# A change to a kernel

A Trainium2 kernel in Tile. Each change is traced through the code before it is run; then its result is given, and at the end why.

## The inputs

From the reference program:

~~~python
D_MODEL = 1024
BATCH = 1
SEQ = 1024
DEPTH = 2
CHUNK = 64
N_MIXERS = 2
EPS = 1e-6
RET_HEADS = 4
RET_QK_DIM = D_MODEL // RET_HEADS
RET_V_DIM = 2 * D_MODEL // RET_HEADS
RET_QK_WIDTH = RET_HEADS * RET_QK_DIM
RET_WIDTH = RET_HEADS * RET_V_DIM
ROPE_BASE = 10000.0
ATT_HEADS = 16
ATT_HEAD_DIM = 2 * D_MODEL // ATT_HEADS
ATT_WIDTH = ATT_HEADS * ATT_HEAD_DIM
LEFT_CHUNKS = 8
BAND = (LEFT_CHUNKS + 1) * CHUNK
MAX_REL = 2 * CHUNK
N_RET_LAYERS = (DEPTH + 1) // 2
N_ATT_LAYERS = DEPTH // 2
DEPTH_2 = 1
POOL_WINDOWS = (2, 4, 8, 16)
POOL_WIDTH = D_MODEL // 2
POOL_GROUP = POOL_WIDTH // len(POOL_WINDOWS)
N_HEADS = 8
QK_NOPE = 64
QK_ROPE = 32
QK_HEAD = QK_NOPE + QK_ROPE
V_HEAD = 64
ATTN_WIDTH = N_HEADS * V_HEAD
Q_LORA = D_MODEL // 4
KV_LORA = D_MODEL // 8
MIX_WIDTH = POOL_WIDTH + ATTN_WIDTH
IN_SPLITS = (POOL_WIDTH, POOL_WIDTH, Q_LORA, KV_LORA, QK_ROPE, ATTN_WIDTH)
IN_WIDTH = sum(IN_SPLITS)
ROPE_THETA = 10000.0
Q_BLOCK = 128
def setup_inputs(seed=0):
    out = dict(first_inputs(seed))
    for name, value in second_inputs(seed + 1).items():
        if name != "x":
            out[name + "_2"] = value
    return out
def setup_inputs(seed=0):
    import zlib
    import numpy as np
    out = dict(_drawn_inputs(seed))
    spreads = {}
    factors = {'att_q_g': 8.0,
     'att_k_g': 8.0,
     'att_rel_bias': 2.772,
     'ada_b_2': 6.256,
     'norm_g_2': 6.959,
     'pool_scale_2': 8.0,
     'g_q_lat_2': 8.0,
     'w_uq_2': 5.587,
     'g_kv_lat_2': 8.0,
     'g_qnorm_2': 8.0,
     'g_knorm_2': 8.0}
    for name, (base, spread) in spreads.items():
        noise = np.random.default_rng([zlib.crc32(name.encode()), seed]).standard_normal(out[name].shape)
        drawn = base * np.exp(spread * noise) if base else spread * noise
        out[name] = __import__('jax').numpy.asarray(drawn.astype(out[name].dtype))
    for name, factor in factors.items():
        out[name] = (out[name] * factor).astype(out[name].dtype)
    return out
~~~

## The kernel

This version passes the check below. Parts that the changes do not touch are left out, as marked.

~~~python
import math
from contextlib import ExitStack
import numpy as np
import concourse.bass as bass
import concourse.tile as tile
from concourse import mybir
from concourse.masks import make_identity
from concourse._compat import with_exitstack
F32 = mybir.dt.float32
F32R = mybir.dt.float32r
I32 = mybir.dt.int32
AF = mybir.ActivationFunctionType
ALU = mybir.AluOpType
AX = mybir.AxisListType
DRAM = bass.MemoryType.DRAM
PSUM = bass.MemoryType.PSUM
P = 128
S = 1024
D = 1024
NT = S // P
KB = D // P
EPS = 1e-6
BIG = 1e30
TWO_PI = 2.0 * math.pi
MAGIC = 12582912.0
_INS = ["x", "c", "positions", "norm_g", "ada_w", "ada_b", "ret_w_in", "ret_gn_g", "ret_w_out", "att_w_in",
# ... lines 27 to 29 left out
def _split_const(v, bits, n):
    parts = []
    for _ in range(n - 1):
        e = math.floor(math.log2(abs(v)))
        q = 2.0 ** (e - bits + 1)
        part = math.floor(v / q) * q
        parts.append(part)
        v -= part
    parts.append(float(np.float32(v)))
    return parts
PI_PARTS = _split_const(TWO_PI, 8, 4)
def _shape_consts():
    gam = 1.0 - 2.0 ** (-5.0 - np.arange(4, dtype=np.float64))
    j = np.arange(P)[:, None]
    i = np.arange(P)[None, :]
    dec = np.zeros((4, P, 3, P), np.float32)
    for h in range(4):
# ... lines 47 to 54 left out
    edge = np.ones((4, 16), np.float32)
    for gi, w in enumerate((2, 4, 8, 16)):
        for t in range(8):
            lo, hi = max(t - w // 2, 0), t + (w - w // 2)
            edge[gi, t] = w / (hi - lo)
            tt = S - 8 + t
            lo, hi = tt - w // 2, min(tt + (w - w // 2), S)
            edge[gi, 8 + t] = w / (hi - lo)
    return {"k_dec": dec, "k_inv0": inv0, "k_inv2": inv2, "k_edge": edge.reshape(1, 64)}
_CONSTS = _shape_consts()
GAMMA = [1.0 - 2.0 ** (-5.0 - h) for h in range(4)]
@with_exitstack
def trio_kernel(ctx: ExitStack, tc: tile.TileContext, a: dict, out: bass.AP):
    nc = tc.nc
    uid = [0]
    def nm(s):
        uid[0] += 1
        return f"{s}_{uid[0]}"
    hp = ctx.enter_context(tc.tile_pool(name="hp", bufs=16))
    gp = ctx.enter_context(tc.tile_pool(name="gp", bufs=1))
    pst = {}
    dp = ctx.enter_context(tc.tile_pool(name="dp", bufs=1, space=DRAM))
    PS_MAIN = {"pj": 3, "ot": 1, "b1": 2, "b2": 1}
    PS_ATT = {"ot": 1, "b1": 3, "b2": 2}
    def open_psum(cfg):
        g = tc.tile_pool(name=nm("ps"), bufs=1, space=PSUM, reuse_waits="tile")
        pst["guard"], pst["ps"], pst["cfg"] = g, g.__enter__(), cfg
    def close_psum():
        pst["guard"].__exit__(None, None, None)
    def bank(tag="pj"):
        return pst["ps"].tile([P, 512], F32, tag=tag, name=nm(tag), bufs=pst["cfg"][tag])
    def bank2():
        return pst["ps"].tile([P, 2, 512], F32, tag="b2", name=nm("b2"), bufs=pst["cfg"]["b2"])
    open_psum(PS_MAIN)
    def f5(cols=512):
        return gp.tile([P, 512], F32, tag="f5", name=nm("f5"), bufs=6)[:, :cols]
    def col(n, name):
        return gp.tile([P, n], F32, tag=name, name=nm(name))
    def small(n, tag="sml"):
        return gp.tile([P, n], F32, tag=tag, name=nm(tag), bufs=8)
    ident = gp.tile([P, P], F32, tag="ident", name="ident")
    make_identity(nc, ident)
    ones = gp.tile([P, P], F32, tag="ones", name="ones")
# ... lines 98 to 102 left out
    def tt(eng, o, i0, i1, op):
        eng.tensor_tensor(o, i0, i1, op=op)
    def sub_lo(eng, lo, src, hi):
        return eng.tensor_tensor(lo, src, hi.bitcast(F32), op=ALU.subtract)
    def rows_to_cols(dst, dram_rows, n, raw=False):
        r = gp.tile([32, P], F32, tag="rows", name=nm("rows"), bufs=2)
        nc.sync.dma_start(r[:n], dram_rows)
        ps = bank("b1")
        nc.tensor.transpose(ps[:, :n], r[:n, :], ident[:n, :n])
        nc.vector.tensor_copy(dst, ps[:, :n])
    def rstd_of(dst, ssq, inv_n, n):
        t = small(8)
        nc.gpsimd.tensor_scalar(t[:, :n], ssq, inv_n, EPS, op0=ALU.mult, op1=ALU.add)
        nc.gpsimd.tensor_tensor(dst, t[:, :n], nhalf[:, :n], op=ALU.pow)
    def stage(shape):
        return gp.tile(shape, F32, tag="wst", name=nm("wst"), bufs=2)
    def w_tile(shape):
        return (gp.tile(shape, F32R, tag="whi", name=nm("whi"), bufs=4),
                gp.tile(shape, F32R, tag="wlo", name=nm("wlo"), bufs=4))
    def split_w(st, shape, eng=None):
        hi, lo = w_tile(shape)
        nc.scalar.copy(hi, st)
        sub_lo(eng or nc.gpsimd, lo, st, hi)
        return hi, lo
    def load_w(src):
        for k0 in range(0, KB, 4):
            st = stage([P, 4, 256])
            dst = st if len(src.shape) == 3 else st.rearrange("p k (s n) -> p k s n", s=2)
            if len(src.shape) == 3:
                nc.sync.dma_start(dst, src[:, k0:k0 + 4])
            else:
                for s_ in range(2):
                    nc.sync.dma_start(dst[:, :, s_], src[:, k0:k0 + 4, s_])
            for k1 in range(0, 4, 2):
                yield k0 + k1, split_w(st[:, k1:k1 + 2, :], [P, 2, 256])
    def wcols(w, c0):
        return w.rearrange("(k p) n -> p k n", p=P)[:, :, c0:c0 + 256]
    def drain(g):
        for _ in g:
            pass
    def merge(ga, ta, gb, tb, rest=False):
        done_a = done_b = 0.0
        while True:
            first = done_a / ta <= done_b / tb
            c = next(ga if first else gb, None)
            if c is None:
                if not rest:
                    drain(gb if first else ga)
                return
            if first:
                done_a += c
            else:
                done_b += c
    def chain(*gens):
        for g in gens:
            yield from g
    def proj_t(hT, src, done):
        bg_slot()
        wt = list(load_w(src))
        for half in range(2):
            tk = slice(half * 512, half * 512 + 512)
            ps = [bank() for _ in range(2)]
            for k0, (hi, lo) in wt:
                for cb in range(2):
                    cs = slice(cb * P, cb * P + P)
                    for k in (k0, k0 + 1):
                        hh, hl = hT[k]
                        nc.tensor.matmul(ps[cb], hi[:, k - k0, cs], hh[:, tk], start=(k == 0), stop=False)
                        nc.tensor.matmul(ps[cb], hi[:, k - k0, cs], hl[:, tk], start=False, stop=False)
                        nc.tensor.matmul(ps[cb], lo[:, k - k0, cs], hh[:, tk], start=False, stop=(k == KB - 1))
                        yield 0.65
            done(half, ps)
    def proj_n(hT, src, done):
        bg_slot()
        wt = list(load_w(src))
        for th in range(2):
            ps = [bank().rearrange("p (t c) -> p t c", t=2) for _ in range(2)]
            for k0, (hi, lo) in wt:
                for t4 in range(4):
                    t = 4 * th + t4
                    tk = slice(t * P, t * P + P)
                    o = ps[t4 // 2][:, t4 % 2, :]
                    for k in (k0, k0 + 1):
                        hh, hl = hT[k]
                        nc.tensor.matmul(o, hh[:, tk], hi[:, k - k0, :], start=(k == 0 and t % 2 == 0), stop=False)
                        nc.tensor.matmul(o, hh[:, tk], lo[:, k - k0, :], start=False, stop=False)
                        nc.tensor.matmul(o, hl[:, tk], hi[:, k - k0, :], start=False,
                                         stop=(k == KB - 1 and t % 2 == 1))
                    yield 0.65
                    if k0 == KB - 2 and t % 2 == 1:
                        done(2 * th + t4 // 2, ps[t4 // 2])
    def silu_cols(c_ap, name):
        cc = col(8, name)
        rows_to_cols(cc, c_ap.rearrange("o (k p) -> (o k) p", p=P), 8)
        th = small(8)
        nc.scalar.activation(th, cc, AF.Tanh, scale=0.5)
        cs = col(8, name + "s")
        nc.vector.scalar_tensor_tensor(cs, th, 1.0, cc, op0=ALU.add, op1=ALU.mult)
        nc.vector.tensor_scalar(cs, cs, 0.5, None, op0=ALU.mult)
        return cs
    def ada_chunk(cs, w, b, c0, alloc=None, eng=None):
        acc = gp.tile([P, 512], F32, tag="acc", name=nm("acc"), bufs=2)
        src = w.rearrange("(k p) n -> p k n", p=P)
        for k2 in range(4):
            st = alloc() if alloc else gp.tile([P, 2, 512], F32, tag="ast", name=nm("ast"), bufs=1)
            (eng or nc.sync).dma_start(st, src[:, 2 * k2:2 * k2 + 2, c0:c0 + 512])
            for i in range(2):
                k = 2 * k2 + i
                if k == 0:
                    nc.vector.tensor_scalar(acc, st[:, 0, :], cs[:, 0:1], None, op0=ALU.mult)
                else:
                    nc.vector.scalar_tensor_tensor(acc, st[:, i, :], cs[:, k:k + 1], acc, op0=ALU.mult, op1=ALU.add)
        br = (alloc() if alloc else gp.tile([P, 2, 512], F32, tag="ast", name=nm("ast"), bufs=1))[0:1, 0, :]
# ... lines 216 to 218 left out
    def ada_cols(acc):
        ps = bank("b1")
        for i in range(4):
            nc.tensor.matmul(ps[:, i:i + 1], acc[:, i * P:i * P + P], ones[:, 0:1], start=True, stop=True)
        return ps
    mods = {}
    def ada_prep(l, c_ap, g_ap):
        mods[l] = dict(cs=silu_cols(c_ap, f"c{l}"), A=col(8, f"A{l}"), B=col(8, f"B{l}"), ng=col(8, f"ng{l}"))
        rows_to_cols(mods[l]["ng"], g_ap.rearrange("o (k p) -> (o k) p", p=P), 8)
    def ada_col_steps(l, w, b, alloc=None, eng=None):
        m = mods[l]
        for c in range(2):
            sl = slice(4 * c, 4 * c + 4)
            acc = ada_chunk(m["cs"], w, b, 1024 + 512 * c, alloc, eng)
            yield
            ps = ada_cols(acc)
            nc.vector.scalar_tensor_tensor(m["A"][:, sl], ps[:, :4], 1.0, m["ng"][:, sl], op0=ALU.add, op1=ALU.mult)
            acc = ada_chunk(m["cs"], w, b, 512 * c, alloc, eng)
            yield
            ps = ada_cols(acc)
            nc.vector.tensor_copy(m["B"][:, sl], ps[:, :4])
    def ada_gate_steps(l, w, b, gscale=1.0):
        g = gp.tile([P, D], F32, tag="gate", name=nm("gate"))
        mods[l]["gate"] = g
        for c in range(2):
            acc = ada_chunk(mods[l]["cs"], w, b, 2048 + 512 * c)
            yield
            ps = bank("b1")
            nc.tensor.matmul(ps, ones, acc, start=True, stop=True)
            nc.scalar.activation(g[:, 512 * c:512 * c + 512], ps, AF.Copy, scale=gscale)
    bg = []
    bg_n = [0]
    def bg_slot():
        bg_n[0] += 1
        if bg_n[0] % 3 == 0:
            while bg:
                try:
                    next(bg[0])
                    break
                except StopIteration:
                    bg.pop(0)
    def bg_flush():
        while bg:
            for _ in bg.pop(0):
                pass
    def alloc_hT():
        return [(hp.tile([P, S], F32R, tag="h", name=nm("hh")), hp.tile([P, S], F32R, tag="h", name=nm("hl")))
                for _ in range(KB)]
    def norm_pair(pool, l, hT, xts, tp):
# ... lines 268 to 270 left out
        for i, xt in enumerate(xts):
            xn = pool.tile([P, D], F32, tag="xn", name=nm("xn"), bufs=2)
# ... lines 273 to 279 left out
        for k2 in range(KB // 2):
# ... lines 281 to 285 left out
            for kk in range(2):
                k = 2 * k2 + kk
                tmp = f5(256)
                A, B = m["A"][:, k:k + 1], m["B"][:, k:k + 1]
                nc.vector.tensor_scalar(tmp, ps[:, kk, :], A, B, op0=ALU.mult, op1=ALU.add)
                nc.scalar.copy(hT[k][0][:, tk], tmp)
                sub_lo(nc.gpsimd, hT[k][1][:, tk], tmp, hT[k][0][:, tk])
    def load_wout(src, nk, c, colscale, alloc, wt, eng=None):
        cs = slice(512 * c, 512 * c + 512)
        for kp in range(nk // 2):
            st = stage([P, 2, 512])
            nc.sync.dma_start(st, src[:, 2 * kp:2 * kp + 2, cs])
            for i in range(2):
                k = 2 * kp + i
                hi, lo = alloc(k)
                if colscale is None:
                    nc.scalar.copy(hi, st[:, i, :])
                    sub_lo(eng or nc.vector, lo, st[:, i, :], hi)
                else:
                    sc = colscale[:, k:k + 1]
                    nc.scalar.activation(hi, st[:, i, :], AF.Copy, scale=sc)
                    nc.vector.scalar_tensor_tensor(lo, st[:, i, :], sc, hi.bitcast(F32),
                                                   op0=ALU.mult, op1=ALU.subtract)
                wt.append((hi, lo))
            yield 1.0
    def hp_page(k):
        t = hp.tile([P, 2, 512], F32R, tag="h", name=nm("wo"))
        return t[:, 0, :], t[:, 1, :]
    def out_rows(nk, wt, ys, ytile, t, done):
        ps = bank()
        for k4 in range(nk // 4):
# ... lines 317 to 326 left out
        done(t, ps)
    def out_first(l, w_out, nk, ys, x_src, x_dst, colscale, env):
        wt = []
        drain(load_wout(w_out.rearrange("(k p) n -> p k n", p=P), nk, 0, colscale, hp_page, wt))
        def done(t, ps):
            rows = slice(t * P, t * P + P)
            tmp = f5()
            nc.vector.tensor_tensor(tmp, ps, mods[l]["gate"][:, 0:512], op=ALU.mult)
            xo = f5()
            nc.sync.dma_start(xo, x_src[rows, 0:512])
            nc.vector.tensor_tensor(xo, xo, tmp, op=ALU.add)
            nc.scalar.dma_start(x_dst[rows, 0:512], xo)
        for t in range(NT):
            yield from out_rows(nk, wt, ys, lambda: env["yt"](), t, done)
    def out_second(l, w_out, nk, ys, x_src, x_dst, colscale, nxt, first, env):
        cs = slice(512, 1024)
        with tc.tile_pool(name=nm("po"), bufs=1, reuse_waits="tile") as po:
            def alloc(k):
                if k < 4:
                    return w_tile([P, 512])
                t = po.tile([P, 2, 512], F32R, tag="ow", name=nm("ow"), bufs=12)
                return t[:, 0, :], t[:, 1, :]
            env["yt"] = lambda: po.tile([P, 2, 4, P], F32R, tag="yt", name=nm("yt"), bufs=6)
# ... lines 350 to 354 left out
            def done(t, ps):
                rows = slice(t * P, t * P + P)
                tmp = f5()
                nc.vector.tensor_tensor(tmp, ps, mods[l]["gate"][:, cs], op=ALU.mult)
# ... lines 359 to 364 left out
                xt = po.tile([P, D], F32, tag="xt", name=nm("xt"), bufs=2)
# ... lines 366 to 375 left out
    def trig(ang, cos, sin, k):
        for _ in range(2):
            nc.vector.tensor_scalar(k, ang, 1.0 / TWO_PI, MAGIC, op0=ALU.mult, op1=ALU.add)
            nc.vector.tensor_scalar(k, k, -MAGIC, None, op0=ALU.add)
            for c in PI_PARTS:
                nc.vector.scalar_tensor_tensor(ang, k, -c, ang, op0=ALU.mult, op1=ALU.add)
        nc.vector.tensor_scalar(ang, ang, 3.1415925, -3.1415925, op0=ALU.min, op1=ALU.max)
        nc.scalar.activation(sin, ang, AF.Sin)
        nc.scalar.activation(k, ang, AF.Abs)
        nc.scalar.activation(cos, k, AF.Sin, scale=-1.0, bias=halfpi[:, 0:1])
    x0 = a["x"][0]
    xs = [dp.tile([S, D], F32, name=f"xs{i}") for i in range(2)]
    ys = [[dp.tile([P, 2, nk, P], F32, name=f"ys{l}_{t}") for t in range(NT)] for l, nk in enumerate((16, 16, 8))]
    ada_prep(0, a["c"], a["norm_g"][0:1])
    cos2 = gp.tile([P, NT, 16], F32, tag="cos2", name="cos2")
    sin2 = gp.tile([P, NT, 16], F32, tag="sin2", name="sin2")
    hT = alloc_hT()
    with tc.tile_pool(name="l0", bufs=1, reuse_waits="tile") as lp:
        cosT = lp.tile([P, S], F32, tag="cs", name="cosT", bufs=2)
        sinT = lp.tile([P, S], F32, tag="cs", name="sinT", bufs=2)
        sg_st = [dp.tile([S, 512], F32, name=f"sg0_{h}") for h in range(4)]
        def qk_tile(dt=F32R):
            return lp.tile([P, S], dt, tag="qk", name=nm("qk"), bufs=8)
# ... lines 399 to 404 left out
        ab = lp.tile([P, 16], F32, tag="ab", name="ab")
        rows_to_cols(ab, a["ada_b"][0:1, 0:2048].rearrange("o (k p) -> (o k) p", p=P), 16)
        nc.vector.tensor_scalar(ab[:, 8:16], ab[:, 8:16], 1.0, None, op0=ALU.add)
        def ada_part(c):
            sl = slice(4 * c, 4 * c + 4)
            for c0 in (1024, 0):
                acc = gp.tile([P, 512], F32, tag="acc", name=nm("acc"), bufs=2)
                src = a["ada_w"][0].rearrange("(k p) n -> p k n", p=P)
                c0 += 512 * c
                for k2 in range(4):
                    st = lp.tile([P, 2, 512], F32, tag="v", name=nm("ada0"), bufs=8)
# ... lines 416 to 419 left out
                            nc.vector.tensor_scalar(acc, st[:, 0, :], m["cs"][:, 0:1], None, op0=ALU.mult)
                        else:
                            nc.vector.scalar_tensor_tensor(acc, st[:, i, :], m["cs"][:, k:k + 1], acc,
                                                           op0=ALU.mult, op1=ALU.add)
# ... lines 424 to 446 left out
        def turn_x(k, q4, ps):
            for i in range(4):
                nc.tensor.transpose(ps[:, i * P:i * P + P], x_tiles[4 * q4 + i][:, k * P:k * P + P], ident)
            tmp = f5()
            A, B = m["A"][:, k:k + 1], m["B"][:, k:k + 1]
            if q4 and k >= 4:
                nc.vector.tensor_scalar(tmp, ps, A, B, op0=ALU.mult, op1=ALU.add)
            else:
                nc.scalar.activation(tmp, ps, AF.Identity, scale=A, bias=B)
            tk = slice(512 * q4, 512 * q4 + 512)
            nc.scalar.copy(hT[k][0][:, tk], tmp)
            return sub_lo(nc.vector if q4 or k % 2 else nc.gpsimd, hT[k][1][:, tk], tmp, hT[k][0][:, tk])
# ... lines 459 to 465 left out
        def gate_proj(h):
            for c in range(2):
                def done(tp, ps, c=c):
                    th = f5().rearrange("p (t c) -> p t c", t=2)
                    nc.scalar.activation(th, ps, AF.Tanh, scale=0.5)
                    nc.vector.scalar_tensor_tensor(th, th, 1.0, ps, op0=ALU.add, op1=ALU.mult)
                    nc.sync.dma_start(
                        sg_st[h][256 * tp:256 * tp + 256, 256 * c:256 * c + 256].rearrange("(t p) c -> p t c", p=P), th)
                yield from proj_n(hT, wcols(w, 4096 + 512 * h + 256 * c), done)
        def qkv_proj(h, res):
# ... lines 476 to 492 left out
            vt = [(lp.tile([P, 2, 512], F32R, tag="v", name=nm("vh"), bufs=8),
                   lp.tile([P, 2, 512], F32R, tag="v", name=nm("vl"), bufs=8)) for _ in range(4)]
            for c in range(2):
                cs = slice(256 * c, 256 * c + 256)
                def done(tp, ps, cs=cs):
                    nc.scalar.copy(vt[tp][0][:, :, cs], ps)
                    sub_lo(nc.vector, vt[tp][1][:, :, cs], ps, vt[tp][0][:, :, cs])
                yield from proj_n(hT, wcols(w, 2048 + 512 * h + 256 * c), done)
            res.append(vt)
        def retention(h, res):
            dec = lp.tile([P, 3, P], F32, tag="dec", name=nm("dec"))
            nc.sync.dma_start(dec, a["k_dec"][h])
            (q1, q2), (kk1, kk2), vt = res
            def score(p, j):
                qs = slice(256 * p, 256 * p + 256)
                js = slice(P * j, P * j + P)
                ps = bank("b1")[:, :256]
                for b, (kt, qt) in enumerate(((kk1, q1), (kk2, q2))):
                    nc.tensor.matmul(ps, kt[0][:, js], qt[0][:, qs], start=(b == 0), stop=False)
                    nc.tensor.matmul(ps, kt[0][:, js], qt[1][:, qs], start=False, stop=False)
                    nc.tensor.matmul(ps, kt[1][:, js], qt[0][:, qs], start=False, stop=(b == 1))
                i0 = 1 if j == 2 * p + 1 else 0
                cs = slice(P * i0, 256)
                st = f5(256)
                d0 = 2 * p + i0 - j
                f = 1.0 if d0 < 2 else GAMMA[h] ** (P * (d0 - 1))
                d1 = min(d0, 1)
                nc.vector.scalar_tensor_tensor(st[:, cs], ps[:, cs], f,
                                               dec[:, d1:d1 + 2 - i0, :].rearrange("p a b -> p (a b)"),
                                               op0=ALU.mult, op1=ALU.mult)
                sT = lp.tile([P, 2, 256], F32R, tag="sT", name=nm("sT"), bufs=4)
                nc.scalar.copy(sT[:, 0, cs], st[:, cs])
                sub_lo(nc.gpsimd, sT[:, 1, cs], st[:, cs], sT[:, 0, cs])
                return sT, i0
            def value(p, j, sT, i0, o):
                vh, vl = vt[j // 2]
                for i in range(i0, 2):
                    isl = slice(P * i, P * i + P)
                    last = j == 2 * p + i
                    nc.tensor.matmul(o[:, i, :], sT[:, 0, isl], vh[:, j % 2, :], start=(j == 0), stop=False)
                    nc.tensor.matmul(o[:, i, :], sT[:, 0, isl], vl[:, j % 2, :], start=False, stop=False)
                    nc.tensor.matmul(o[:, i, :], sT[:, 1, isl], vh[:, j % 2, :], start=False, stop=last)
# ... lines 535 to 549 left out
            def store(t, sg):
                ps = bank("ot")
                for b in range(4):
                    nc.tensor.transpose(ps[:, b * P:b * P + P], sg[:, b * P:b * P + P], ident)
                yo = lp.tile([P, 2, 512], F32R, tag="yo", name=nm("yo"), bufs=1)
                nc.scalar.copy(yo[:, 0, :], ps)
                sub_lo(nc.vector, yo[:, 1, :], ps, yo[:, 0, :])
                (nc.scalar if h == 3 else nc.sync).dma_start(
                    ys[0][t][:, :, 4 * h:4 * h + 4, :],
                    yo.bitcast(F32).rearrange("p a (k c) -> p a k c", k=4))
# ... lines 560 to 582 left out
        def gate_done(h, c):
            def done(tp, ps):
                th = f5().rearrange("p (t c) -> p t c", t=2)
                nc.scalar.activation(th, ps, AF.Tanh, scale=0.5)
                nc.vector.scalar_tensor_tensor(th, th, 1.0, ps, op0=ALU.add, op1=ALU.mult)
                nc.sync.dma_start(
                    sg_st[h][256 * tp:256 * tp + 256, 256 * c:256 * c + 256].rearrange("(t p) c -> p t c", p=P), th)
            return done
# ... lines 591 to 621 left out
        posi = lp.tile([P, S], I32, tag="v", name="posi", bufs=8)
        nc.sync.dma_start(posi, a["positions"].partition_broadcast(P))
        ang = lp.tile([P, S], F32, tag="v", name="ang", bufs=8)
        kk = lp.tile([P, S], F32, tag="v", name="kk", bufs=8)
# ... lines 626 to 628 left out
        pi2 = lp.tile([8, P], I32, tag="pi2", name="pi2")
        nc.sync.dma_start(pi2, a["positions_2"].rearrange("o (t p) -> (o t) p", p=P))
        pf2 = lp.tile([8, P], F32, tag="pf2", name="pf2")
        nc.vector.tensor_copy(pf2, pi2)
        ps = bank("b1")
# ... lines 634 to 649 left out
        for h in range(4):
# ... lines 651 to 655 left out
            else:
                bg_flush()
                env = {"left": 50.0, "yt": lambda: lp.tile([P, 2, 4, P], F32R, tag="cs", name=nm("yt"), bufs=2)}
# ... lines 659 to 667 left out
    rbd = dp.tile([16, P, 768], F32, name="rbd")
    rb1 = dp.tile([16, 768], F32, name="rb1")
    with tc.tile_pool(name="l1", bufs=1, reuse_waits="tile") as lp:
        rt = lp.tile([16, 768], F32, tag="s", name="rt", bufs=4)
        rr = lp.tile([16, 257], F32, tag="s", name="rr", bufs=4)
# ... lines 673 to 679 left out
        rows = gp.tile([32, P], F32, tag="rows", name=nm("rows"), bufs=2)
        nc.sync.dma_start(rows[0:1], a["att_q_g"])
        nc.sync.dma_start(rows[1:2], a["att_k_g"])
        ps = bank("b1")
# ... lines 684 to 691 left out
        def head_proj(h, res):
            hc = slice(h * P, h * P + P)
            tl = [(lp.tile([P, S], F32R, tag="qk", name=nm("qk"), bufs=8),
                   lp.tile([P, S], F32R, tag="qk", name=nm("qk"), bufs=8)) for _ in range(2)]
# ... lines 696 to 726 left out
            vh = lp.tile([P, NT, P], F32R, tag="v", name=nm("vh"), bufs=4)
            vl = lp.tile([P, NT, P], F32R, tag="v", name=nm("vl"), bufs=4)
            sgt = lp.tile([P, S], F32, tag="sg", name=nm("sg"), bufs=2)
            def done_vg(half, pvg):
                tk = slice(512 * half, 512 * half + 512)
                vf = f5()
                nc.scalar.copy(vf, pvg[0])
                th = f5()
                nc.scalar.activation(th, pvg[1], AF.Tanh, scale=0.5)
                nc.vector.scalar_tensor_tensor(sgt[:, tk], th, 1.0, pvg[1], op0=ALU.add, op1=ALU.mult)
                todo.append(lambda: trans_v(half, vf))
            def trans_v(half, vf):
                pt = bank("b1")
                for i in range(4):
                    nc.tensor.transpose(pt[:, i * P:i * P + P], vf[:, i * P:i * P + P], ident)
                vsl = slice(4 * half, 4 * half + 4)
                p4 = pt.rearrange("p (t c) -> p t c", t=4)
                nc.scalar.copy(vh[:, vsl, :], p4)
                sub_lo(nc.vector, vl[:, vsl, :], p4, vh[:, vsl, :])
# ... lines 746 to 760 left out
        def attention(h, res):
            (tl, (vh, vl), sgt) = res
            nb = lp.tile([P, 640], F32, tag="nb", name=nm("nb"), bufs=2)
# ... lines 764 to 769 left out
            def score(t):
                j0 = max(0, t - 4)
                n_k = (t + 1 - j0) * P
                ts_ = slice(t * P, t * P + P)
                sp = bank2()
                parts = [(0, n_k)] if n_k <= 512 else [(0, 320), (320, 640)]
                for i, (c0, c1) in enumerate(parts):
                    ksl = slice(j0 * P + c0, j0 * P + c1)
                    dst = sp[:, i, :c1 - c0]
                    nc.tensor.matmul(dst, qh[:, ts_], kh[:, ksl], start=True, stop=False)
                    nc.tensor.matmul(dst, qh[:, ts_], kl[:, ksl], start=False, stop=False)
                    nc.tensor.matmul(dst, ql[:, ts_], kh[:, ksl], start=False, stop=True)
                st = lp.tile([P, 640], F32, tag="s", name=nm("s"), bufs=4)
                mx = small(1, "m1")
                np_ = len(parts)
                w_ = n_k // np_
                nc.vector.tensor_tensor_reduce(
                    out=st[:, :n_k].rearrange("p (a b) -> p a b", a=np_), in0=sp[:, :np_, :w_],
                    in1=nb[:, 640 - n_k:].rearrange("p (a b) -> p a b", a=np_), scale=1.0, scalar=3e38,
                    op0=ALU.add, op1=ALU.min, accum_out=mx[:, 0:1])
                sm = small(1, "m2")
                nc.scalar.activation(st[:, :n_k], st[:, :n_k], AF.Exp, scale=-1.0, bias=mx[:, 0:1],
                                     accum_out=sm[:, 0:1])
                rv = small(1, "m3")
                nc.vector.reciprocal(rv, sm)
                nc.gpsimd.tensor_scalar(st[:, :n_k], st[:, :n_k], rv[:, 0:1], 1.0, op0=ALU.mult, op1=ALU.mult)
                probs[t] = (st, j0)
            def keys(p):
                return list(range(max(0, 2 * p - 4), 2 * p + 2))
            def turn(p, g):
# ... lines 800 to 809 left out
                pT = lp.tile([P, 2, 2, 256], F32R, tag="pT", name=nm("pT"), bufs=3)
# ... lines 811 to 814 left out
            def value(p, g):
# ... lines 816 to 825 left out
                if 2 * g + 2 == len(js):
                    yf = f5(256)
                    nc.vector.tensor_tensor(yf, ot, sgt[:, 256 * p:256 * p + 256], op=ALU.mult)
                    yo = lp.tile([P, 2, 256], F32R, tag="yo", name=nm("yo"), bufs=2)
# ... lines 830 to 847 left out
        for h in range(16):
# ... lines 849 to 857 left out
            else:
                bg_flush()
                env = {"left": 60.0, "yt": lambda: lp.tile([P, 2, 4, P], F32R, tag="qk", name=nm("yt"), bufs=8)}
# ... lines 861 to 868 left out
    sg2d = dp.tile([512, S], F32, name="sg2d")
    with tc.tile_pool(name="l2", bufs=1, reuse_waits="tile") as lp:
        glat = col(3, "glat")
        rows = gp.tile([32, P], F32, tag="rows", name=nm("rows"), bufs=2)
        nc.sync.dma_start(rows[0:2], a["g_q_lat_2"].rearrange("o (k p) -> (o k) p", p=P))
        nc.sync.dma_start(rows[2:3], a["g_kv_lat_2"])
        ps = bank("b1")
# ... lines 876 to 879 left out
        gqk = gp.tile([P, 2, 96], F32, tag="gqk", name="gqk")
        nc.sync.dma_start(gqk[:, 0, :], a["g_qnorm_2"].partition_broadcast(P))
        nc.sync.dma_start(gqk[:, 1, :], a["g_knorm_2"].partition_broadcast(P))
        edge = gp.tile([P, 64], F32, tag="edge", name="edge")
# ... lines 884 to 886 left out
        grow = gp.tile([2, 96], F32, tag="grow", name="grow")
        nc.sync.dma_start(grow[0:1], a["g_qnorm_2"])
        nc.sync.dma_start(grow[1:2], a["g_knorm_2"])
        ps = bank("b1")
# ... lines 891 to 896 left out
        def gain_tab(name, tab, which, c0):
            g_ = lp.tile([P, NT, 16], F32, tag=name, name=name)
            nc.vector.tensor_tensor(g_, tab, gqk[:, which, c0:c0 + 16].unsqueeze(1).to_broadcast([P, NT, 16]),
                                    op=ALU.mult)
            return g_
        qc1, qs2 = gain_tab("qc1", cos2, 0, 64), gain_tab("qs2", sin2, 0, 80)
        qs1, qc2 = gain_tab("qs1", sin2, 0, 64), gain_tab("qc2", cos2, 0, 80)
        latT = [(lp.tile([P, S], F32R, tag="lat", name=nm("lat"), bufs=6),
                 lp.tile([P, S], F32R, tag="lat", name=nm("lat"), bufs=6)) for _ in range(3)]
        kr = lp.tile([P, NT, 32], F32, tag="kr", name="kr")
        kss = lp.tile([P, NT], F32, tag="kss", name="kss")
        for part, c0 in enumerate((1024, 1280)):
            def done(tp, ps, part=part):
# ... lines 910 to 921 left out
                for i in range(2):
                    nc.vector.tensor_scalar(ln[:, i, :wd], ps[:, i, :wd], rs[:, i:i + 1], None, op0=ALU.mult)
                if part == 1:
                    nc.vector.tensor_copy(kr[:, 2 * tp:2 * tp + 2, :], ps[:, :, 128:160])
                pt = bank("b1").rearrange("p (b t c) -> p b t c", b=2, t=2)
                for b in range(wd // P):
                    for i in range(2):
                        nc.tensor.transpose(pt[:, b, i, :], ln[:, i, b * P:b * P + P], ident)
                for b in range(wd // P):
                    hi, lo = latT[2 * part + b]
                    sc = glat[:, 2 * part + b:2 * part + b + 1]
                    src = pt[:, b].rearrange("p t c -> p (t c)")
                    nc.scalar.activation(hi[:, tk], src, AF.Copy, scale=sc)
                    nc.vector.scalar_tensor_tensor(lo[:, tk], src, sc, hi[:, tk].bitcast(F32),
                                                   op0=ALU.mult, op1=ALU.subtract)
            drain(proj_n(hT, wcols(w, c0), done))
        nc.vector.tensor_tensor(kr, kr, gqk[:, 1, 64:96].unsqueeze(1).to_broadcast([P, NT, 32]), op=ALU.mult)
        krr = lp.tile([P, NT, 32], F32, tag="krr", name="krr")
        ra = f5(128).rearrange("p (t c) -> p t c", t=NT)
        nc.vector.tensor_tensor(krr[:, :, 0:16], kr[:, :, 0:16], cos2, op=ALU.mult)
        nc.vector.tensor_tensor(ra, kr[:, :, 16:32], sin2, op=ALU.mult)
        nc.vector.tensor_tensor(krr[:, :, 0:16], krr[:, :, 0:16], ra, op=ALU.subtract)
        nc.vector.tensor_tensor(krr[:, :, 16:32], kr[:, :, 16:32], cos2, op=ALU.mult)
        rb = f5(128).rearrange("p (t c) -> p t c", t=NT)
        nc.vector.tensor_tensor(rb, kr[:, :, 0:16], sin2, op=ALU.mult)
        nc.vector.tensor_tensor(krr[:, :, 16:32], krr[:, :, 16:32], rb, op=ALU.add)
        wuq = a["w_uq_2"][0].rearrange("(k p) n -> p k n", p=P)
        wukv = a["w_ukv_2"][0]
        def second_stage(g):
            st = stage([P, 2, 384])
            nc.sync.dma_start(st, wuq[:, :, 384 * g:384 * g + 384])
            qwh, qwl = [lp.tile([P, 2, 384], F32R, tag="s", name=nm("qw"), bufs=4) for _ in range(2)]
# ... lines 954 to 957 left out
            kw = lp.tile([P, 2, 512], F32R, tag="v", name=nm("kw"), bufs=2)
# ... lines 959 to 962 left out
            def turn(t, src, which):
                tk = slice(t * P, t * P + P)
                pt = bank("b1").rearrange("p (h c) -> p h c", h=4)
                for hh in range(4):
                    nc.tensor.transpose(pt[:96, hh, :], src[:, hh, :], ident)
                o = lp.tile([96, 2, 4, P], F32R, tag="t2", name=nm("t2"), bufs=3)
# ... lines 969 to 976 left out
            for t in range(NT):
# ... lines 978 to 985 left out
                lh, ll = latT[2]
                nc.tensor.matmul(pk, lh[:, tk], kwh, start=True, stop=False)
                nc.tensor.matmul(pk, lh[:, tk], kwl, start=False, stop=False)
                nc.tensor.matmul(pk, ll[:, tk], kwh, start=False, stop=True)
                yield 1.6
                qkv = lp.tile([P, 896], F32, tag="qkv", name=nm("qkv"), bufs=2)
# ... lines 992 to 1001 left out
                nc.vector.tensor_reduce(ssq[:, 4:8], kn[:, :, 0:64], axis=AX.X, op=ALU.add)
                nc.vector.tensor_scalar(ssq[:, 4:8], ssq[:, 4:8], kss[:, t:t + 1], None, op0=ALU.add)
                rs = small(8)
                rstd_of(rs, ssq, 1.0 / 96, 8)
# ... lines 1006 to 1020 left out
                v_ = lp.tile([P, 4, 2, 64], F32R, tag="vst", name=nm("vst"), bufs=2)
# ... lines 1022 to 1031 left out
        qk2 = [[dp.tile([96, 2, 4, S], F32, name=f"qk2_{g}_{i}") for i in range(2)] for g in range(2)]
        v2 = [dp.tile([P, NT, 4, 2, 64], F32, name=f"v2_{g}") for g in range(2)]
        def gate_attn(c):
            def done(half, pg):
                for cb in range(2):
                    ps = pg[cb]
                    th = f5()
                    nc.scalar.activation(th, ps, AF.Tanh, scale=0.5)
                    nc.vector.scalar_tensor_tensor(th, th, 1.0, ps, op0=ALU.add, op1=ALU.mult)
                    r0 = 256 * c + 128 * cb
                    nc.sync.dma_start(sg2d[r0:r0 + P, 512 * half:512 * half + 512], th)
            yield from proj_t(hT, wcols(w, 1440 + 256 * c), done)
        merge(chain(gate_attn(0), gate_attn(1)), 41.5, chain(second_stage(0), second_stage(1)), 40.0)
        for c in range(2):
            pooled = []
            n_ = S + 16
            us = [lp.tile([P, n_], F32, tag="s", name=nm("u"), bufs=4) for _ in range(2)]
            for u in us:
                nc.gpsimd.memset(u[:, 0:8], 0.0)
                nc.gpsimd.memset(u[:, S + 8:n_], 0.0)
            def done(half, pu, us=us):
                for cb in range(2):
                    nc.scalar.copy(us[cb][:, 8 + 512 * half:8 + 512 * half + 512], pu[cb])
            drain(proj_t(hT, wcols(w, 256 * c), done))
            for cb in range(2):
                gi = 2 * c + cb
                win = (2, 4, 8, 16)[gi]
                u = us[cb]
                cur = lp.tile([P, n_], F32, tag="s", name=nm("u"), bufs=4)
                nc.gpsimd.tensor_tensor(cur[:, 1:n_], u[:, 0:n_ - 1], u[:, 1:n_], op=ALU.add)
                lo_, hi_ = 1, n_
                sh = 1
                while 2 * sh < win:
                    nxt_ = lp.tile([P, n_], F32, tag="s", name=nm("u"), bufs=4)
# ... lines 1066 to 1076 left out
                pw = lp.tile([P, 2, P], F32R, tag="pw", name=nm("pw"), bufs=2)
                nc.scalar.copy(pw[:, 0, :], pwf)
                sub_lo(nc.gpsimd, pw[:, 1, :], pwf, pw[:, 0, :])
                pr = lp.tile([P, S], F32, tag="v", name=nm("pr"), bufs=2)
                for half in range(2):
                    tk = slice(512 * half, 512 * half + 512)
                    dT = lp.tile([P, 2, 512], F32R, tag="pT", name=nm("dT"), bufs=3)
                    nc.scalar.copy(dT[:, 0, :], m_[:, tk])
                    sub_lo(nc.gpsimd, dT[:, 1, :], m_[:, tk], dT[:, 0, :])
                    po_ = bank("b1")
                    nc.tensor.matmul(po_, pw[:, 0, :], dT[:, 0, :], start=True, stop=False)
                    nc.tensor.matmul(po_, pw[:, 0, :], dT[:, 1, :], start=False, stop=False)
                    nc.tensor.matmul(po_, pw[:, 1, :], dT[:, 0, :], start=False, stop=True)
                    nc.vector.tensor_scalar(pr[:, tk], po_, psc[:, gi:gi + 1], None, op0=ALU.mult)
                pooled.append(pr)
            def done(half, pg, c=c, pooled=pooled):
                tk = slice(512 * half, 512 * half + 512)
                for cb in range(2):
# ... lines 1095 to 1100 left out
                    yo = lp.tile([P, 2, 512], F32R, tag="pT", name=nm("yo"), bufs=3)
                    nc.scalar.copy(yo[:, 0, :], th)
                    sub_lo(nc.gpsimd, yo[:, 1, :], th, yo[:, 0, :])
                    for i in range(4):
                        nc.sync.dma_start(ys[2][4 * half + i][:, :, gi, :], yo[:, :, P * i:P * i + P].bitcast(F32))
            drain(proj_t(hT, wcols(w, 512 + 256 * c), done))
        bg_flush()
        close_psum()
        open_psum(PS_ATT)
        def load_head(h):
            g, hh = divmod(h, 4)
            qk = []
            for which in range(2):
                for i in range(2):
                    if h == 0:
                        pg = lp.tile([96, S], F32R, tag="lat", name=nm("qk2"), bufs=6)
                    else:
                        pg = hp.tile([96, S], F32R, tag="h", name=nm("qk2"))
                    nc.sync.dma_start(pg.bitcast(F32), qk2[g][which][:, i, hh, :])
                    qk.append(pg)
            vv = lp.tile([P, NT, 2, 64], F32R, tag="lat", name=nm("v2"), bufs=6)
            nc.sync.dma_start(vv.bitcast(F32), v2[g][:, :, hh])
            sg = lp.tile([64, S], F32, tag="t2", name=nm("sg"), bufs=3)
            nc.sync.dma_start(sg, sg2d[64 * h:64 * h + 64, :])
            return qk, vv, sg
        heads, probs, acc_o, turned = {}, {}, {}, {}
        def score(n, i):
            h, p = divmod(n, 4)
            if h >= 8:
                return
            if h == 0 and h not in heads:
                heads[h] = load_head(h)
            (qh, ql, kh, kl), _, _ = heads[h]
            isl = slice(256 * p + P * i, 256 * p + P * i + P)
            sp = bank2()
            for kq in range(2):
                ks = slice(512 * kq, 512 * kq + 512)
                nc.tensor.matmul(sp[:, kq, :], qh[:, isl], kh[:, ks], start=True, stop=False)
                nc.tensor.matmul(sp[:, kq, :], qh[:, isl], kl[:, ks], start=False, stop=False)
                nc.tensor.matmul(sp[:, kq, :], ql[:, isl], kh[:, ks], start=False, stop=True)
            mx = small(1, "m1")
            spf = sp.rearrange("p a b -> p (a b)")
            nc.vector.tensor_reduce(mx, spf, axis=AX.X, op=ALU.min)
            sx = lp.tile([P, S], F32, tag="s", name=nm("s"), bufs=4)
            sm = small(1, "m2")
            nc.scalar.activation(sx, spf, AF.Exp, scale=-1.0, bias=mx[:, 0:1], accum_out=sm[:, 0:1])
            rv = small(1, "m3")
            nc.vector.reciprocal(rv, sm)
            nc.gpsimd.tensor_scalar(sx, sx, rv[:, 0:1], 1.0, op0=ALU.mult, op1=ALU.mult)
            probs[n, i] = sx
        def turn(n, j2):
            pp = bank("b1").rearrange("p (j t c) -> p j t c", j=2, t=2)
            for u in range(2):
                j = 2 * j2 + u
                for i in range(2):
                    nc.tensor.transpose(pp[:, u, i, :], probs[n, i][:, j * P:j * P + P], ident)
            pT = lp.tile([P, 2, 2, 256], F32R, tag="pT", name=nm("pT"), bufs=3)
            ppf = pp.rearrange("p j t c -> p j (t c)")
            nc.scalar.copy(pT[:, 0], ppf)
            sub_lo(nc.vector, pT[:, 1], ppf, pT[:, 0])
            turned[n, j2] = pT
        def value(n, j2):
            h, p = divmod(n, 4)
            _, vv, sg = heads[h]
            if j2 == 0:
                acc_o[n] = bank("ot")[:, :256]
            ot, pT = acc_o[n], turned.pop((n, j2))
            for u in range(2):
                j = 2 * j2 + u
# ... lines 1170 to 1181 left out
            nc.vector.tensor_tensor(yf[:64], ot[:64], ob[:64], op=ALU.add)
            nc.gpsimd.tensor_tensor(yf[:64], yf[:64], sg[:, 256 * p:256 * p + 256], op=ALU.mult)
            yo = lp.tile([64, 2, 256], F32R, tag="vst", name=nm("yo2"), bufs=2)
            nc.scalar.copy(yo[:, 0, :], yf[:64])
            sub_lo(nc.gpsimd, yo[:, 1, :], yf[:64], yo[:, 0, :])
            r0 = 64 * (h % 2)
            for i in range(2):
                nc.sync.dma_start(ys[2][2 * p + i][r0:r0 + 64, :, 4 + h // 2, :],
                                    yo[:, :, P * i:P * i + P].bitcast(F32))
        def attention2(n0, n1):
            for n in range(n0, n1):
                if n % 4 == 1 and n < 28:
                    heads[n // 4 + 1] = load_head(n // 4 + 1)
                score(n + 1, 0)
                turn(n, 0)
                yield 1.75
                if n > n0:
                    value(n - 1, 3)
                turn(n, 1)
                value(n, 0)
                yield 1.5
                score(n + 1, 1)
                turn(n, 2)
                value(n, 1)
                turn(n, 3)
                yield 2.7
                value(n, 2)
                yield 0.5
            value(n1 - 1, 3)
            yield 0.5
        wo = [[], []]
        wo_src = a["w_out_2"][0].rearrange("(k p) n -> p k n", p=P)
        def lat_page(k):
            if k < 4:
                return hp_page(k)
            t = lp.tile([P, 2, 512], F32R, tag="lat", name=nm("wo"), bufs=6)
            return t[:, 0, :], t[:, 1, :]
        def after(prev, fn):
            if prev is None:
                return fn()
            with tc.issue_after(getattr(prev, "ins", prev)):
                return fn()
        def final_rows():
            ld = [None]
            def chained(dst, src):
                ld[0] = after(ld[0], lambda: nc.sync.dma_start(dst, src))
            def loads(t):
                y, xo = [], []
                for k4 in range(2):
                    y.append(lp.tile([P, 2, 4, P], F32R, tag=("v", "t2")[k4], name=nm("yt"), bufs=(2, 3)[k4]))
                    chained(y[-1].bitcast(F32), ys[2][t][:, :, 4 * k4:4 * k4 + 4, :])
                for c in range(2):
                    xo.append(f5())
                    chained(xo[-1], xs[1][t * P:t * P + P, 512 * c:512 * c + 512])
                return y, xo
            nxt = loads(0)
            for t in range(NT):
                y, xo = nxt
                if t + 1 < NT:
                    nxt = loads(t + 1)
                for c in range(2):
                    cs = slice(512 * c, 512 * c + 512)
                    ps = bank()
                    for k in range(8):
                        hi, lo = wo[c][k]
                        y_, i = y[k // 4], k % 4
                        nc.tensor.matmul(ps, y_[:, 0, i, :], hi, start=(k == 0), stop=False)
                        nc.tensor.matmul(ps, y_[:, 0, i, :], lo, start=False, stop=False)
                        nc.tensor.matmul(ps, y_[:, 1, i, :], hi, start=False, stop=(k == 7))
                        if k % 2:
                            yield 1.3
                    tmp = f5()
                    nc.vector.tensor_tensor(tmp, ps, mods[2]["gate"][:, cs], op=ALU.mult)
                    nc.vector.tensor_tensor(xo[c], xo[c], tmp, op=ALU.add)
                    chained(out[0][t * P:t * P + P, cs], xo[c])
        score(0, 0)
        score(0, 1)
        drain(attention2(0, 8))
        att = attention2(8, 28)
        merge(att, 100.0, load_wout(wo_src, 8, 0, None, hp_page, wo[0], nc.gpsimd), 4.0)
        close_psum()
        open_psum({"pj": 3, "ot": 1, "b1": 2, "b2": 1})
        att = attention2(28, 32)
        merge(att, 8.0, load_wout(wo_src, 8, 1, None, lat_page, wo[1], nc.gpsimd), 4.0, rest=True)
        rows = final_rows()
        merge(att, 14.0, rows, 14.0)
    close_psum()
def kernel(**inputs):
    import numpy as _np
    import concourse.bacc as _bacc
    import concourse.tile as _tile
    from concourse import mybir as _mybir
    from concourse.bass_utils import run_bass_kernel_spmd as _run
    nc = _bacc.Bacc("TRN2", target_bir_lowering=False, num_devices=1)
    host = {}
    for name in _INS:
        arr = _np.ascontiguousarray(inputs[name])
        if name == "att_rel_bias":
            name, arr = "k_rrev", _np.ascontiguousarray(arr[0][:, ::-1])
        host[name] = arr
    host.update(_CONSTS)
    arrays, args = {}, {}
    for name, arr in host.items():
        arrays[f"in_{name}_dram"] = arr
        args[name] = nc.dram_tensor(f"in_{name}_dram", arr.shape, _mybir.dt.from_np(arr.dtype),
                                    kind="ExternalInput").ap()
    out = nc.dram_tensor("out_0_dram", (1, S, D), _mybir.dt.float32, kind="ExternalOutput").ap()
    with _tile.TileContext(nc, schedule_with_timeline_sim=True) as tc:
        trio_kernel(tc, args, out)
    r = _run(nc, [arrays], core_ids=[0])
    return r.results[0]["out_0_dram"]
~~~

## The check

Each version is built for the chip and then run in the instruction-level simulator with its race detector on. The run must end, and the outputs must be finite and agree with the reference within bounds. A version can fail by a data race, a semaphore race, a deadlock, NaN or inf, wrong values, a read of memory that it has not written, or a refusal by the build. The simulator fills memory that was never written with NaN and refuses most reads of bytes that still belong to an earlier tile. Tile gives a tile its slot at its first write; tiles of one tag take their slots in the order in which the code first writes them, while other ready work may be reordered; a deadlock over slots is found when the kernel is built.

## Change 1, to the kernel above

~~~diff
--- before.py
+++ after.py
@@ -1,3 +1,4 @@
+import itertools
 import math
 from contextlib import ExitStack
 import numpy as np
@@ -1123,7 +1124,7 @@
             sg = lp.tile([64, S], F32, tag="t2", name=nm("sg"), bufs=3)
             nc.sync.dma_start(sg, sg2d[64 * h:64 * h + 64, :])
             return qk, vv, sg
-        heads, probs, acc_o, turned = {}, {}, {}, {}
+        heads, probs, acc_o, turned, stored = {}, {}, {}, {}, set()
         def score(n, i):
             h, p = divmod(n, 4)
             if h >= 8:
@@ -1185,6 +1186,7 @@
             nc.scalar.copy(yo[:, 0, :], yf[:64])
             sub_lo(nc.gpsimd, yo[:, 1, :], yf[:64], yo[:, 0, :])
             r0 = 64 * (h % 2)
+            stored.add(n)
             for i in range(2):
                 nc.sync.dma_start(ys[2][2 * p + i][r0:r0 + 64, :, 4 + h // 2, :],
                                     yo[:, :, P * i:P * i + P].bitcast(F32))
@@ -1212,7 +1214,7 @@
         wo = [[], []]
         wo_src = a["w_out_2"][0].rearrange("(k p) n -> p k n", p=P)
         def lat_page(k):
-            if k < 4:
+            if k >= 4:
                 return hp_page(k)
             t = lp.tile([P, 2, 512], F32R, tag="lat", name=nm("wo"), bufs=6)
             return t[:, 0, :], t[:, 1, :]
@@ -1229,7 +1231,8 @@
                 y, xo = [], []
                 for k4 in range(2):
                     y.append(lp.tile([P, 2, 4, P], F32R, tag=("v", "t2")[k4], name=nm("yt"), bufs=(2, 3)[k4]))
-                    chained(y[-1].bitcast(F32), ys[2][t][:, :, 4 * k4:4 * k4 + 4, :])
+                chained(y[0].bitcast(F32), ys[2][t][:, :, 0:4, :])
+                chained(y[1][:, :, 0:3, :].bitcast(F32), ys[2][t][:, :, 4:7, :])
                 for c in range(2):
                     xo.append(f5())
                     chained(xo[-1], xs[1][t * P:t * P + P, 512 * c:512 * c + 512])
@@ -1239,32 +1242,39 @@
                 y, xo = nxt
                 if t + 1 < NT:
                     nxt = loads(t + 1)
-                for c in range(2):
-                    cs = slice(512 * c, 512 * c + 512)
-                    ps = bank()
-                    for k in range(8):
-                        hi, lo = wo[c][k]
-                        y_, i = y[k // 4], k % 4
-                        nc.tensor.matmul(ps, y_[:, 0, i, :], hi, start=(k == 0), stop=False)
-                        nc.tensor.matmul(ps, y_[:, 0, i, :], lo, start=False, stop=False)
-                        nc.tensor.matmul(ps, y_[:, 1, i, :], hi, start=False, stop=(k == 7))
-                        if k % 2:
-                            yield 1.3
-                    tmp = f5()
-                    nc.vector.tensor_tensor(tmp, ps, mods[2]["gate"][:, cs], op=ALU.mult)
-                    nc.vector.tensor_tensor(xo[c], xo[c], tmp, op=ALU.add)
-                    chained(out[0][t * P:t * P + P, cs], xo[c])
+                banks = [bank() for _ in range(2)]
+                order = [(c, k) for c in range(2) for k in range(7)] + [(0, 7), (1, 7)]
+                if 28 + t // 2 in stored:
+                    order = [(c, k) for c in range(2) for k in range(8)]
+                late = False
+                for c, k in order:
+                    if k == 7 and not late:
+                        while 28 + t // 2 not in stored:
+                            yield 0.65
+                        chained(y[1][:, :, 3:4, :].bitcast(F32), ys[2][t][:, :, 7:8, :])
+                        late = True
+                    hi, lo = wo[c][k]
+                    y_, i, ps = y[k // 4], k % 4, banks[c]
+                    nc.tensor.matmul(ps, y_[:, 0, i, :], hi, start=(k == 0), stop=False)
+                    nc.tensor.matmul(ps, y_[:, 0, i, :], lo, start=False, stop=False)
+                    nc.tensor.matmul(ps, y_[:, 1, i, :], hi, start=False, stop=(k == 7))
+                    if k == 7:
+                        cs = slice(512 * c, 512 * c + 512)
+                        tmp = f5()
+                        nc.vector.tensor_tensor(tmp, ps, mods[2]["gate"][:, cs], op=ALU.mult)
+                        nc.vector.tensor_tensor(xo[c], xo[c], tmp, op=ALU.add)
+                        chained(out[0][t * P:t * P + P, cs], xo[c])
+                    yield 0.65
         score(0, 0)
         score(0, 1)
         drain(attention2(0, 8))
         att = attention2(8, 28)
-        merge(att, 100.0, load_wout(wo_src, 8, 0, None, hp_page, wo[0], nc.gpsimd), 4.0)
+        w1 = load_wout(wo_src, 8, 1, None, lat_page, wo[1], nc.gpsimd)
+        merge(att, 100.0, chain(load_wout(wo_src, 8, 0, None, hp_page, wo[0], nc.gpsimd), itertools.islice(w1, 2)), 6.0)
         close_psum()
         open_psum({"pj": 3, "ot": 1, "b1": 2, "b2": 1})
-        att = attention2(28, 32)
-        merge(att, 8.0, load_wout(wo_src, 8, 1, None, lat_page, wo[1], nc.gpsimd), 4.0, rest=True)
-        rows = final_rows()
-        merge(att, 14.0, rows, 14.0)
+        drain(w1)
+        merge(attention2(28, 32), 24.0, final_rows(), 24.0)
     close_psum()
 def kernel(**inputs):
     import numpy as _np
~~~

### Trace

1. The diff, in order.
   - `itertools` is imported.
   - A set `stored` is added.
   - `value` does `stored.add(n)` before its two stores to `ys[2][2p+i]`.
   - `lat_page` swaps halves: k 0..3 take tag `lat` (6 buffers), k 4..7 take `hp` tag `h` (16 buffers).
   - `loads(t)` fills `y[1]` only for k 4..6. A late chained DMA fills index 3 (k = 7).
   - Each row holds two `pj` banks and follows an `order` list.
   - Two steps of `w1` move into the merge with `attention2(8, 28)`, and the rest drains after the PSUM pool is reopened.
   - `attention2(28, 32)` now merges with `final_rows()`.

2. Generator split. `load_wout` with nk = 8 runs kp = 0..3 and yields after each pair of pages. `itertools.islice(w1, 2)` takes kp 0 and 1, appending k = 0..3 to `wo[1]`, and does not ask for a third item. `drain(w1)` resumes at kp = 2 and appends k = 4..7. `wo[1]` is therefore complete, in order, before `final_rows` reads `wo[c][k]`. `load_wout` uses no PSUM, so the pool swap between its halves touches nothing of it.

3. Do the four `lat` pages fit during the attention? The tag has 6 slots. Head 0's four pages were last read by score(3), long before n = 8. What remains is `vv`, one per head. `heads[n // 4 + 1] = load_head(...)` runs at n = 9, 13, 17, 21, 25, while the previous head's last `value(n - 1, 3)` comes at n = 8, 12, and so on. So at most two `vv` are live. The merge, with totals 100 and 6, reaches the pages at about done_a = 67 and 83, near n = 18 and n = 21. At n = 21: vv5, vv6 and 4 pages make 6. At n = 25: vv6, vv7 and 4 pages make 6, since vv5's last use, value(23, 3), was written at n = 24. Exactly full, yet each release precedes the allocation in code order. Sizes agree: `[P, 2, 512]` and `[P, 8, 2, 64]` are both 4096 B per partition.

4. Tag `h`. During the merge, `wo[0]` takes 8 slots and two heads take 4 each: 16. At n = 25 head 5's q/k pages are free, because score(23) was written at n = 22. `drain(w1)` comes after all of `attention2(8, 28)`. Head 6's final score(27) was issued at n = 26, so 8 + 4 (head 7) + 4 new = 16. This too is full but not over.

5. Are the early loads reading blocks still unwritten? `value` stores head h at block `4 + h // 2`. Blocks 4..6 hold heads 0..5, and block 7 holds head 6 in partitions 0..63 and head 7 in 64..127. Head 6 ends at n = 27, finished inside `attention2(8, 28)`, whose trailing `value(n1 - 1, 3)` is drained by `merge`. Blocks 0..3 were written by the pooling code. Head 7, part p, is n = 28 + p and writes rows 2p and 2p + 1, so row t needs n = 28 + t // 2. That is exactly the test used: t = 0 waits for 28, t = 3 for 29, t = 7 for 31.

6. Does the flag precede the store? `stored.add(n)` stands a few lines above the two `dma_start` calls, but `value` contains no yield in the printed lines, so `final_rows` cannot run between them. The branch that leaves `value` for j2 < 3 lies in the omitted lines 1170 to 1181. The printed tail reads `yf`, `ob` and the finished `ot`, and sits at function level, which is consistent with running only for the last j2. The late load is therefore written after the store to the same DRAM tile, and Tile gives it the RAW wait. The Trainium skill's DMA page says that two DMAs on one queue are not ordered and that the completion semaphore is what orders them; that dependency wait supplies it.

7. Bytes of `y[1]`. Indices 0..2 come from `[:, :, 4:7, :]`, shape [128, 2, 3, 128], and index 3 from `[:, :, 7:8, :]`. k = 7 maps to `y[1]`, i = 3. The first (0, 7) or (1, 7) reached in either order issues the late load before its matmul, and `late` stops a second one. Every matmul operand is written.

8. Does the merge end? While row t spins it yields 0.65, which advances done_b and hands the turn to the attention. If the attention finishes first, `drain(gb)` runs with 31 already in `stored`. `final_rows` cannot finish first, because t = 7 needs 31. No endless Python loop exists.

9. Slots in the merged tail.
   - `t2` has 3: head 7's `sg`, y[1](t), y[1](t+1). loads(t+2) is written after row t's last matmul.
   - `v` has 2: y[0](t), y[0](t+1).
   - `f5` has 6: four `xo`, leaving two. The omitted lines may use `f5` for `yf` and `ob`, which would make six. Those die within one `value` call, and `tmp` is requested outside it.
   - `pj` has 3: row t+1's second bank needs row t's first, whose `tensor_tensor` was written earlier. The printed attention code uses `ot`, `b1` and `b2` only.

10. Could the sync chain lock up? The chain is loads(t+1), late(t), out(t, 0), out(t, 1). late(0) waits on the stores of n = 28, which feed from instructions written earlier and depend on nothing in the chain past that point. loads(t+1) needs only slots freed by row t-1. Every edge points backward in code order, so no cycle forms.

11. PSUM groups. In the split order two groups are open together, but `banks[0]` and `banks[1]` are separate banks. The PSUM page says `first_mm` clears bits only over the bank holding the output, so `start=(k == 0)` in one leaves the other's partial sum alone. Each bank gets 24 matmuls, k = 7 last with stop, and VectorE reads after that. The banks reopen as 3 + 1 + 2 + 2 = 8.

12. Weighing: no fault was found. The riskiest new access is the late DMA of block 7 into `y[1]`, closed by `while 28 + t // 2 not in stored` together with the tracked DRAM dependency. Next is the full `lat` tag at n = 21 and 25, closed by the count of two live `vv`. The forecast is a pass, with the omitted part of `value` as the residual risk.

Verdict before the run: it passes the check (chance of passing: 88 in 100).

### Result

The version passed the check.

## Why change 1 passed

A near version produced NaN or inf:

~~~text
NonfiniteError: ys2_0_95 has 16384 nan elements, 50%
~~~

From that version to this one:

~~~diff
--- before.py
+++ after.py
@@ -1125,5 +1125,5 @@
             nc.sync.dma_start(sg, sg2d[64 * h:64 * h + 64, :])
             return qk, vv, sg
-        heads, probs, acc_o, turned = {}, {}, {}, {}
+        heads, probs, acc_o, turned, stored = {}, {}, {}, {}, set()
         def score(n, i):
             h, p = divmod(n, 4)
@@ -1187,4 +1187,5 @@
             sub_lo(nc.gpsimd, yo[:, 1, :], yf[:64], yo[:, 0, :])
             r0 = 64 * (h % 2)
+            stored.add(n)
             for i in range(2):
                 nc.sync.dma_start(ys[2][2 * p + i][r0:r0 + 64, :, 4 + h // 2, :],
@@ -1236,5 +1237,4 @@
                     xo.append(f5())
                     chained(xo[-1], xs[1][t * P:t * P + P, 512 * c:512 * c + 512])
-                chained(y[1][:, :, 3:4, :].bitcast(F32), ys[2][t][:, :, 7:8, :])
                 return y, xo
             nxt = loads(0)
@@ -1245,7 +1245,13 @@
                 banks = [bank() for _ in range(2)]
                 order = [(c, k) for c in range(2) for k in range(7)] + [(0, 7), (1, 7)]
-                if t == NT - 1:
+                if 28 + t // 2 in stored:
                     order = [(c, k) for c in range(2) for k in range(8)]
-                for n_, (c, k) in enumerate(order):
+                late = False
+                for c, k in order:
+                    if k == 7 and not late:
+                        while 28 + t // 2 not in stored:
+                            yield 0.65
+                        chained(y[1][:, :, 3:4, :].bitcast(F32), ys[2][t][:, :, 7:8, :])
+                        late = True
                     hi, lo = wo[c][k]
                     y_, i, ps = y[k // 4], k % 4, banks[c]
~~~

The likeliest break is row t's k = 7 operand, block 7 of `ys[2][t]`. Head 6 fills partitions 0 to 63 before n = 28; head 7, part p, fills 64 to 127 in `value(28 + p, 3)`, which now interleaves with `final_rows()`. From the data alone, Tile makes a load wait for a store to the bytes it reads only if the code has already written that store. `while 28 + t // 2 not in stored:` delays the late `chained(...)` until `stored.add(n)` has run; the printed tail of `value` has no yield between that line and its stores. The load thus gets a dependency on them.

In the near version, `loads(t)` issued the block 7 load itself. The merge takes the attention's first step, `score(29, 0)` and `turn(28, 0)`, then `loads(0)`, so the load precedes `value(28, 3)`. It covers 128 x 2 x 128 = 32768 elements; head 7's unwritten half is 64 x 2 x 128 = 16384, the message's count and its 50%. `ys2_0` is layer 2, row tile 0. The rule, a load gets a data dependency only on earlier-written stores to the bytes it reads, follows from program-order dependency tracking; the message confirms the missing half. The near order has not run on a chip, where the load would take stale DRAM.

The trace in hindsight. The forecast was right. Steps 5 and 6 decide it: head 7 is the only late writer, and the flag puts the load after its stores.

Step 3 has one false detail: "comes at n = 8". At n = 8 the `if n > n0` test is false, as n0 = 8; `value(7, 3)` is written at the end of `attention2(0, 8)`. Its "near n = 21" for the last two pages recounts to n = 20, since 77.4 + 1.75 + 1.5 + 2.7 = 83.35 passes 83.33. The tag `lat` still peaks at 6.

Step 6 rested partly on the left-out lines 1170 to 1181, and step 9's `f5` count on a guess about `yf` and `ob`; the pass shows that neither point fails in the simulator, though not whether `yf` and `ob` do take `f5`.

To carry over. When two generators that share a DRAM buffer are merged, check for each load that every store to its bytes is written earlier in the interleaved order, partition half by half.
